# A change to a kernel

A Trainium2 kernel in Tile. Each change is traced through the code before it is run; then its result is given, and at the end why.

## The inputs

From the reference program:

~~~python
D_MODEL = 1024
BATCH = 1
SEQ = 1024
DEPTH = 1
CHUNK = 64
P_DIM = 256
SB_HEAD_DIM = 64
SB_WIDTH = 3 * D_MODEL // 8
SB_HEADS = SB_WIDTH // SB_HEAD_DIM
SB_QBLOCK = 128
ML_HEADS = 4
ML_WIDTH = 3 * D_MODEL // 8
ML_HEAD_DIM = ML_WIDTH // ML_HEADS
CONV_K = 4
SGU_WIDTH = D_MODEL - SB_WIDTH - ML_WIDTH
SGU_GROUPS = 4
SGU_GROUP_DIM = SGU_WIDTH // SGU_GROUPS
SGU_BLOCK = 128
IN_SPLITS = (SB_WIDTH, SB_WIDTH, SB_WIDTH, ML_WIDTH, ML_WIDTH, ML_WIDTH, ML_WIDTH, ML_HEADS, ML_HEADS, SGU_WIDTH, SGU_WIDTH)
N_IN = 3 * SB_WIDTH + 4 * ML_WIDTH + 2 * ML_HEADS + 2 * SGU_WIDTH
N_GROUPS = 4
EXPERTS_PER_GROUP = 8
N_EXPERTS = N_GROUPS * EXPERTS_PER_GROUP
TOP_K = 2
D_EXPERT = D_MODEL // 4
MOE_BLOCK = 512
EPS = 1e-6
kernel_name = "hymba_style_sb_mlstm_gmlp_hmoe_ple"
F32 = jnp.float32
~~~

The reference program's inputs, by name, type and shape:

~~~text
x: float32 [1, 1024, 1024]
p: float32 [1, 1, 1024, 256]
norm1_g: float32 [1, 1024]
w_in: float32 [1, 1024, 3208]
conv_w: float32 [1, 4, 768]
conv_b: float32 [1, 768]
igate_b: float32 [1, 4]
fgate_b: float32 [1, 4]
mnorm_g: float32 [1, 384]
sb_out_g: float32 [1, 384]
sgu_ln_g: float32 [1, 256]
sgu_ln_b: float32 [1, 256]
sgu_w: float32 [1, 4, 128, 128]
sgu_b: float32 [1, 4, 128]
sgu_out_g: float32 [1, 256]
w_out: float32 [1, 1024, 1024]
norm2_g: float32 [1, 1024]
router_gw: float32 [1, 1024, 4]
router_gb: float32 [1, 4]
router_ew: float32 [1, 1024, 32]
router_eb: float32 [1, 32]
w_gate: float32 [1, 32, 1024, 256]
w_up: float32 [1, 32, 1024, 256]
w_down: float32 [1, 32, 256, 1024]
ple_norm_g: float32 [1, 1024]
ple_gate_w: float32 [1, 1024, 1024]
ple_proj_w: float32 [1, 256, 1024]
final_g: float32 [1024]
~~~

## The kernel

This version passes the check below. Parts that the changes do not touch are left out, as marked.

~~~python
import math
from contextlib import ExitStack
import concourse.bass as bass
import concourse.tile as tile
from concourse import mybir
from concourse.bass import ds
from concourse.masks import make_identity
from concourse._compat import with_exitstack
F32 = mybir.dt.float32
F16 = mybir.dt.float16
I32 = mybir.dt.int32
AF = mybir.ActivationFunctionType
OP = mybir.AluOpType
AX = mybir.AxisListType
PSUM = bass.MemoryType.PSUM
DRAM = bass.MemoryType.DRAM
P = 128
S = 1024
D = 1024
NT = S // P
KT = D // P
EPS = 1e-6
SW = 64.0
ISW = 1.0 / SW
HA = 6
DA = 64
WA = HA * DA
HM = 4
DM = 96
WM = HM * DM
WU = 256
NG = 4
CQA, CKA, CVA = 0, 384, 768
CQB, CKB, CVB, COB = 1152, 1536, 1920, 2304
CUC = 2696
NE = 32
EPG = 8
DE = 256
# ... lines 39 to 41 left out
NB = WM + 8
# ... lines 43 to 45 left out
def hybrid_kernel(ctx, tc, x, p, norm1_g, w_in, conv_w, conv_b, igate_b, fgate_b, mnorm_g, sb_out_g,
                  sgu_ln_g, sgu_ln_b, sgu_w, sgu_b, sgu_out_g, w_out, norm2_g,
                  router_gw, router_gb, router_ew, router_eb, w_gate, w_up, w_down,
                  ple_norm_g, ple_gate_w, ple_proj_w, final_g, out, dbg=None, stop=99):
    nc = tc.nc
    dbg = dbg or {}
    def pool(c, name, bufs=1, side="left", space=None):
        kw = {"space": space} if space is not None else {"side": side, "reuse_waits": "tile"}
        return c.enter_context(tc.tile_pool(name=name, bufs=bufs, **kw))
    const = pool(ctx, "const")
    dram = pool(ctx, "dram", space=DRAM)
    ps = pool(ctx, "ps", 1, space=PSUM)
    small = pool(ctx, "small", 4)
    jk = const.tile([P, D], F16, name="jk")
    turn = {}
    def bank(which, name, dt=F32, n=512):
        i = turn.get(which, 0)
        turn[which] = i + 1
        b = which[i % len(which)]
        return ps.tile([P, n], dt, tag="b" + b, name=name)
# ... lines 66 to 68 left out
    def rows(src, n):
        return bass.AP(tensor=src.tensor, offset=src.offset, ap=[[0, P], [1, n]])
    def rsq(ms, n, cnt, name, tag):
        a = small.tile([P, n], F32, name=name + "a", tag=tag + "a")
        nc.vector.tensor_scalar(a, ms, 1.0 / cnt, EPS, op0=OP.mult, op1=OP.add)
        r = small.tile([P, n], F32, name=name + "r", tag=tag + "r")
        nc.gpsimd.tensor_tensor(r, a, nhalf[:, :n], op=OP.pow)
        return r
    def rnorm(src, n, name, tag):
        ms = small.tile([P, 1], F32, name=name, tag=tag + "m")
        nc.scalar.activation(jk[:, :n], src, AF.Square, accum_out=ms)
        return rsq(ms, 1, n, name, tag)
    def split(hi, lo, src, scale):
        nc.scalar.activation(hi, src, AF.Copy, scale=scale)
        nc.vector.scalar_tensor_tensor(lo, src, scale, hi, op0=OP.mult, op1=OP.subtract)
# ... lines 84 to 87 left out
    nc.scalar.preload_act_table_set("natural_log_exp_and_others")
    nhalf = const.tile([P, 8], F32, name="nhalf")
    nc.vector.memset(nhalf, -0.5)
    ident = const.tile([P, P], F32, name="ident")
    make_identity(nc, ident)
    identh = const.tile([P, P], F16, name="identh")
    nc.vector.tensor_copy(identh, ident)
    negm = const.tile([P, P], F16, name="negm")
    nc.vector.memset(negm, 0.0)
    nc.gpsimd.affine_select(negm, negm, pattern=[[-1, P]], compare_op=OP.is_gt, fill=-60000.0,
                            base=0, channel_multiplier=1)
    wmask = const.tile([P, P], F32, name="wmask")
    nc.vector.memset(wmask, 0.0)
    nc.gpsimd.affine_select(wmask, wmask, pattern=[[1, P]], compare_op=OP.is_ge, fill=-1e30,
                            base=0, channel_multiplier=-1)
    tri = const.tile([P, P], F16, name="tri")
    nc.vector.memset(tri, 1.0)
    nc.gpsimd.affine_select(tri, tri, pattern=[[1, P]], compare_op=OP.is_gt, fill=0.0,
                            base=0, channel_multiplier=-1)
    ones = const.tile([P, P], F16, name="ones")
    nc.vector.memset(ones, 1.0)
# ... lines 109 to 123 stand in the diff
    tab = dram.tile([S * NE, 4], I32, name="tab")
    ys = dram.tile([2 * S, D], F32, name="ys")
    cL = ExitStack()
    hp = pool(cL, "hT")
    hTh = hp.tile([P, KT, S], F16, name="hTh")
    hTl = hp.tile([P, KT, S], F16, name="hTl")
    wp = pool(cL, "wp", 2)
    ev = pool(cL, "ev", 2)
    def load_w(name, cols):
        n = sum(c[1] for c in cols)
        wh = wp.tile([P, KT, NB], F16, name=name + "h", tag="wh")
        wl = wp.tile([P, KT, NB], F16, name=name + "l", tag="wl")
        parts = []
        for k0 in range(0, KT, 2):
            st = wp.tile([P, 2, NB], F32, name=f"{name}s{k0}", tag="wst", bufs=3)
            o = 0
            for c0, cn in cols:
                nc.sync.dma_start(st[:, :, o:o + cn],
                                  w_in[0, k0 * P:(k0 + 2) * P, c0:c0 + cn].rearrange("(k q) n -> q k n", q=P))
                o += cn
            parts.append((wh[:, k0:k0 + 2, :n], wl[:, k0:k0 + 2, :n], st[:, :, :n]))
        return wh, wl, parts
    def split_w(W):
        lo = lambda h, l, st: nc.vector.scalar_tensor_tensor(l, st, SW, h, op0=OP.mult, op1=OP.subtract)
        for n, (h, l, st) in enumerate(W[2]):
            if n:
                lo(*W[2][n - 1])
# ... lines 151 to 170 stand in the diff
    cA = ExitStack()
    vp = pool(cA, "vp", 1, "right")
# ... lines 173 to 247 stand in the diff
        sl = slice(half * 512, half * 512 + 512)
        if qp is not None:
            for q, R in ((0, A), (1, B)):
                nc.scalar.activation(QH[R, q, sl], qp[R], AF.Copy, scale=ISW)
            for q, R in ((0, A), (1, B)):
                nc.vector.scalar_tensor_tensor(QL[R, q, sl], qp[R], ISW, QH[R, q, sl], op0=OP.mult, op1=OP.subtract)
            yield
            for T in (QH, QL):
                nc.sync.dma_start(T[B, 0, sl], T[A, 0, sl])
                nc.sync.dma_start(T[A, 1, sl], T[B, 1, sl])
        else:
            for q, R in ((0, A), (1, B)):
                nc.scalar.activation(KS[R, q, sl], kp[R], AF.Copy, scale=ISW)
# ... lines 261 to 272 stand in the diff
        mv = u2.tile([P, NG, 2], F32, name=f"mv{i}", tag="mv")
        for g in range(NG):
            nc.vector.bn_stats(st[:, g], vt[:, g])
            nc.vector.bn_aggr(mv[:, g], st[:, g])
        r = rsq(mv[:, :, 1], NG, 1.0, f"rs{i}", "sv")
        yield
        vn = u2.tile([P, NG, 64], F32, name=f"vn{i}", tag="vn")
        for g in range(NG):
            nc.vector.tensor_scalar(vn[:, g], vt[:, g], mv[:, g, 0:1], r[:, g:g + 1], op0=OP.subtract, op1=OP.mult)
        vf = vn.rearrange("p g d -> p (g d)")
        nc.gpsimd.tensor_tensor(vf, vf, lgb[:, 0], op=OP.mult)
        nc.gpsimd.tensor_tensor(vf, vf, lgb[:, 1], op=OP.add)
        yield
        pm = bank("012", f"pm{i}")
        for g in range(NG):
            nc.tensor.matmul(pm[:, g * 64:(g + 1) * 64], swT[:, g], vn[:, g], start=True, stop=True)
        yield
        yc = u2.tile([P, WU], F32, name=f"yc{i}", tag="yc")
        for g in range(NG):
            gs = slice(g * 64, g * 64 + 64)
            nc.vector.scalar_tensor_tensor(yc[:, gs], pm[:, gs], vec[:, 46 + g:47 + g], u[:, gs],
                                           op0=OP.add, op1=OP.mult)
        yield
        r = rnorm(yc, WU, f"ru{i}", "su")
        yield
# ... lines 298 to 303 stand in the diff
            if n % 2 == 0 and n < 2 * NT:
                live.append(sgu(n // 2))
            for g in list(live):
# ... lines 307 to 316 stand in the diff
        nc.scalar.activation(zr, zr, AF.Ln, bias=one1)
        nc.scalar.activation(zr, zr, AF.Exp, scale=-1.0)
# ... lines 319 to 324 stand in the diff
    def vb_out(pz, t):
        zr = ev.tile([P, HM, DM + 1], F32, name=f"zvb{t}", tag="zr", bufs=3)
        nc.gpsimd.memset(zr[:, :, DM:], 1.0)
        nc.scalar.activation(zr[:, :, :DM], pz[:, :WM].rearrange("p (h d) -> p h d", h=HM), AF.Copy, scale=ISW)
        yield
        nc.sync.dma_start(zvb[t * P:(t + 1) * P, :], zr.rearrange("p h d -> p (h d)"))
    def proj_vb(W):
        for t in range(NT):
            yield projN(f"pvb{t}", W, WM, t), lambda pz: vb_out(pz, t)
    cxs = {}
    def conv_out(pz, jj, half):
        if half == 0:
            cxs[jj] = ev.tile([P, S + 3], F32, name=f"cx{jj}", tag="cx")
            nc.gpsimd.memset(cxs[jj][:, 0:3], 0.0)
        cx_ = cxs[jj]
        nc.scalar.activation(cx_[:, 3 + half * 512:3 + half * 512 + 512], pz, AF.Copy, scale=ISW)
# ... lines 341 to 359 stand in the diff
    def proj_conv(b, W):
        for j in range(3):
            for half in range(2):
# ... lines 363 to 426 stand in the diff
        def scores(self):
            QH, QL, KS = QKS[self.h // 2]
            h, i, n, q = self.h, self.i, self.n, self.h % 2
            tsl = slice(i * P, i * P + P)
            self.z = []
            for s0 in range(0, n, 512):
                m = min(512, n - s0)
                pz = bank("34", f"z{h}{i}{s0}")
                nc.tensor.matmul(pz[:, :m], QH[:, q, tsl], KS[:, q, s0:s0 + m], start=True, stop=False)
                last = s0 + m == n
                nc.tensor.matmul(pz[:, :m], QL[:, q, tsl], KS[:, q, s0:s0 + m], start=False, stop=not last)
                if last:
                    nc.tensor.matmul(pz[:, m - P:m], identh, negm, start=False, stop=True)
                self.z.append((s0, m, pz))
        def clamp(self):
            self.w = 512 if self.n <= 512 else S
            self.zc = at.tile([P, self.w], F32, name=f"zc{self.h}{self.i}", tag=f"zc{self.w}")
            for s0, m, pz in self.z:
                nc.vector.tensor_scalar(self.zc[:, s0:s0 + m], pz[:, :m], 0.125, ZCLAMP, op0=OP.mult, op1=OP.min)
        def softplus(self):
            self.sp = at.tile([P, self.w], F32, name=f"sp{self.h}{self.i}", tag=f"sp{self.w}", bufs=1)
            nc.scalar.activation(self.sp[:, :self.n], self.zc[:, :self.n], AF.Exp)
            nc.scalar.activation(self.sp[:, :self.n], self.sp[:, :self.n], AF.Ln, bias=one1)
        def sums(self):
            n, sp = self.n, self.sp[:, :self.n]
            nc.vector.tensor_tensor_scan(sp[:, ::-1], one1.to_broadcast([P, n]), sp[:, ::-1],
                                         0.0, op0=OP.mult, op1=OP.add)
            nc.gpsimd.tensor_tensor(self.zc[:, :n], self.zc[:, :n], sp, op=OP.subtract)
        def weights(self):
            nc.scalar.activation(self.zc[:, :self.n], self.zc[:, :self.n], AF.Exp)
        def turned(self):
            h, i = self.h, self.i
            self.t = []
            for s0 in range(0, i + 1, 4):
                m = min(4, i + 1 - s0)
                pt = bank("56", f"at{h}{i}{s0}")
                for b in range(m):
                    nc.tensor.transpose(pt[:, b * P:(b + 1) * P], self.zc[:, (s0 + b) * P:(s0 + b + 1) * P], ident)
                self.t.append((m, pt))
        def high(self):
            self.a = []
            for s, (m, pt) in enumerate(self.t):
                ah = at.tile([P, 512], F16, name=f"ah{self.h}{self.i}{s}", tag="ah", bufs=3)
                nc.scalar.activation(ah[:, :m * P], pt[:, :m * P], AF.Copy)
                self.a.append(ah)
        def low(self):
            for s, (m, pt) in enumerate(self.t):
                al = at.tile([P, 512], F16, name=f"al{self.h}{self.i}{s}", tag="al", bufs=3)
                nc.vector.tensor_tensor(al[:, :m * P], pt[:, :m * P], self.a[s][:, :m * P], op=OP.subtract)
                self.a[s] = [(self.a[s][:, b * P:(b + 1) * P], al[:, b * P:(b + 1) * P]) for b in range(m)]
        def values(self):
            self.pa = bank("7", f"av{self.h}{self.i}")[:, :P].rearrange("p (l d) -> p l d", l=2)
            for sb, (ah, al) in enumerate(sum(self.a, [])):
                nc.tensor.matmul(self.pa.rearrange("p l d -> p (l d)"), ah,
                                 V[:, sb, self.h].rearrange("p l d -> p (l d)"), start=(sb == 0), stop=False)
                nc.tensor.matmul(self.pa[:, 0, :], al, V[:, sb, self.h, 0, :], start=False, stop=(sb == self.i))
        def finish(self):
            h, i = self.h, self.i
            nc.vector.tensor_reduce(ya[:, i, h * DA:(h + 1) * DA], self.pa.rearrange("p l d -> p d l"),
                                    axis=AX.X, op=OP.add)
            if h == HA - 1:
                side.append(self.norm())
        def norm(self):
            i = self.i
            r = rnorm(ya[:, i], WA, f"ra{i}", "na")
# ... lines 492 to 509 stand in the diff
                    if pz is not None:
# ... lines 511 to 520 stand in the diff
            yield from run(groups, 0 if nxt else -1)
# ... lines 522 to 534 stand in the diff
            if 0 <= s < NS:
                for f in fns:
                    getattr(steps[s], f)()
        for s in range(NS + LAG):
            for g in fresh:
                if next(g, side) is not side:
                    side.append(g)
            fresh.clear()
            stage(s - 1, "clamp")
            stage(s - 7, "finish")
            stage(s - 5, "high")
            stage(s - 3, "weights")
            stage(s - 1, "softplus")
            stage(s - 2, "sums")
            stage(s - 5, "low")
            advance()
            want = min(NJ, int(NJ * (s + 1) / (NS + LAG - 2)))
            if done < want:
                next(todo)
                done += 1
            stage(s - 6, "values")
            while done < want:
                next(todo)
# ... lines 558 to 560 left out
        while side:
            advance()
    cA.close()
    cO = ExitStack()
    op_ = pool(cO, "op", 1, "right")
    woh = op_.tile([P, KT, D], F16, name="woh")
    wol = op_.tile([P, KT, D], F16, name="wol")
    for k0 in range(0, KT, 2):
        st = op_.tile([P, 2, D], F32, name=f"wos{k0}", tag="wos")
        nc.sync.dma_start(st, w_out[0, k0 * P:(k0 + 2) * P, :].rearrange("(k q) n -> q k n", q=P))
        split(woh[:, k0:k0 + 2], wol[:, k0:k0 + 2], st, SW)
# ... lines 572 to 600 left out
    def route(t, lt):
# ... lines 602 to 608 left out
        nc.scalar.activation(gx, gx, AF.Exp, accum_out=gs)
# ... lines 610 to 626 left out
        Mh = sm(NE, "Mh", F16)
        nc.vector.tensor_tensor(Mh, M[0], M[1], op=OP.add)
        pp_ = bank("2", f"ppos{t}")[:, :NE]
        nc.tensor.matmul(pp_, tri, Mh, start=True, stop=False)
        nc.tensor.matmul(pp_, ones, Macc, start=False, stop=True)
        nc.vector.tensor_tensor(Macc, Macc, Mh, op=OP.add)
        dx = sm(1, "dx")
        nc.vector.tensor_tensor(dx, mx[:, 1:2], mx[:, 0:1], op=OP.subtract)
        nc.scalar.activation(dx, dx, AF.Exp)
        dn = sm(1, "den")
        nc.vector.scalar_tensor_tensor(dn, dx, 1.0, gs, op0=OP.add, op1=OP.mult)
        nc.vector.reciprocal(dn, dn)
        nc.vector.tensor_scalar(vf32[:, t, 0, 2:3], dn, ISW, None, op0=OP.mult)
        nc.vector.scalar_tensor_tensor(vf32[:, t, 1, 2:3], dx, ISW, dn, op0=OP.mult, op1=OP.mult)
        slot = sm(NE, "slot")
        nc.vector.scalar_tensor_tensor(slot, pp_, float(NE), ei, op0=OP.mult, op1=OP.add)
        sf = sm(2, "sf")
        for k in range(2):
            nc.vector.scalar_tensor_tensor(M[k], M[k], 1.0, slot, op0=OP.mult, op1=OP.mult, accum_out=sf[:, k:k + 1])
        si = sm(2, "si", I32)
        nc.vector.tensor_copy(si, sf)
        for k in range(2):
            s_ = nc.gpsimd.indirect_dma_start(
                out=tab, out_offset=bass.IndirectOffsetOnAxis(ap=si[:, k:k + 1], axis=0),
                in_=vals[:, t, k, :], in_offset=None)
            for o in sc:
                tc.declare_no_dep(s_.ins, o.ins, reason="distinct rows")
            sc.append(s_)
    cM = ExitStack()
# ... lines 656 to 663 stand in the diff
        sl = slice(c * P, c * P + P)
        qk = m2.tile([DM, 2 * HM, P], F32, name=f"qk{c}", tag="qk")
        nc.sync.dma_start(qk, zqk.rearrange("(a c) s -> c a s", c=DM)[:, :, sl])
        va = m2.tile([P, HM, DM + 1], F32, name=f"va{c}", tag="va")
        nc.sync.dma_start(va.rearrange("p h d -> p (h d)"), zvb[sl, :])
# ... lines 669 to 677 stand in the diff
            nc.tensor.matmul(pS[:, h * P:(h + 1) * P], qk[:, HM + h], qk[:, h], start=True, stop=True)
        Pm = m2.tile([P, HM, P], F32, name=f"Pm{c}", tag="Pm")
        nc.vector.tensor_tensor(Pm, pS.rearrange("p (h t) -> p h t", t=P), WT, op=OP.mult)
        pn = bank("4", f"pn{c}")
        for h in range(HM):
            nc.tensor.matmul(pn[:, h * 97:(h + 1) * 97], Pm[:, h], va[:, h], start=True, stop=True)
        nd = m2.tile([P, HM, DM + 1], F32, name=f"nd{c}", tag="nd")
        v97 = lambda a: a[:, :HM * 97].rearrange("p (h d) -> p h d", d=97)
        if c:
# ... lines 687 to 693 stand in the diff
        if c < NT - 1:
            pk = bank("7", f"pkt{c}")
            for h in range(HM):
                nc.tensor.transpose(pk[:, h * DM:(h + 1) * DM], qk[:, HM + h], ident[:DM, :DM])
# ... lines 698 to 704 stand in the diff
            if c == 0:
# ... lines 706 to 715 stand in the diff
        hh = m2.tile([P, HM, DM], F32, name=f"hh{c}", tag="hh")
        nc.vector.tensor_tensor(hh, nd[:, :, 0:DM], bc(rd, DM), op=OP.mult)
        tap("hb_raw", lambda d: d[c * P:(c + 1) * P, :].rearrange("q (h d) -> q h d", d=DM), hh)
        ms = small.tile([P, HM], F32, name=f"msm{c}", tag="ms4")
        jk = m2.tile([P, HM, DM], F32, name=f"jkm{c}", tag="jkm")
        nc.gpsimd.tensor_tensor(jk, hh, hh, op=OP.mult)
        nc.vector.tensor_reduce(ms, jk, axis=AX.X, op=OP.add)
        r = rsq(ms, HM, DM, f"rm{c}", "nm")
        nc.vector.tensor_tensor(hh, hh, bc(r, DM), op=OP.mult)
        hf = hh.rearrange("p h d -> p (h d)")
        nc.vector.tensor_tensor(hf, hf, sg, op=OP.mult)
        return hf
    KMAP = (0, 1, 2, 6, 3, 4, 5, 7)
    def out_proj(t, yb):
        sl = slice(t * P, t * P + P)
        yc = o2.tile([P, WU], F32, name=f"ycl{t}", tag="ycl")
        nc.sync.dma_start(yc, zyc[sl, :])
        tap("y", lambda d: d[sl, WA:WA + WM], yb)
        yT = o2.tile([P, 2, KT, P], F16, name=f"yT{t}", tag="yT")
        for a, y in enumerate((ya[:, t], yb)):
            pt = bank("7", f"yt{t}{a}")
            for b in range(3):
                nc.tensor.transpose(pt[:, b * P:(b + 1) * P], y[:, b * P:(b + 1) * P], ident)
            nc.tensor.transpose(pt[:, 3 * P:], yc[:, a * P:(a + 1) * P], ident)
            split(yT[:, 0, 4 * a:4 * a + 4], yT[:, 1, 4 * a:4 * a + 4], pt.rearrange("p (k t) -> p k t", t=P), 1.0)
        xt = o2.tile([P, D], F32, name=f"xr{t}", tag="xr")
        nc.sync.dma_start(xt, x[0, sl, :])
        h2 = o2.tile([P, D], F32, name=f"h2{t}", tag="h2")
        for nh in range(2):
            ns = slice(nh * 512, nh * 512 + 512)
            po = bank("01", f"po{t}{nh}")
            for j, k in enumerate(KMAP):
                mm3(po, (yT[:, 0, j], yT[:, 1, j]), (woh[:, k, ns], wol[:, k, ns]), j == 0, j == KT - 1)
            nc.vector.scalar_tensor_tensor(h2[:, ns], po, ISW, xt[:, ns], op0=OP.mult, op1=OP.add)
        nc.sync.dma_start(h2s[sl, :], h2)
        tap("h2", lambda d: d[sl, :], h2)
        r = rnorm(h2, D, f"ro{t}", "no")
        nc.vector.scalar_tensor_tensor(xt, h2, r, g2, op0=OP.mult, op1=OP.mult)
        hl = o2.tile([P, 2, D], F16, name=f"hl{t}", tag="hl")
# ... lines 755 to 758 left out
        for a in range(2):
            pt = bank("2", f"h2t{t}{a}", F16, 1024)
# ... lines 761 to 771 left out
        nc.vector.scalar_tensor_tensor(lt, ls, ISW, rb, op0=OP.mult, op1=OP.add)
# ... lines 773 to 792 left out
    def expert(e, wg, wu, wd, tb, xg, wst, wx):
        tbf = tb.bitcast(F32)
        gw = [wx.tile([P, KT, 2 * DE], F16, name=f"g{a}{e}", tag=f"g{a}") for a in "hl"]
        dw = [wx.tile([P, 2, D], F16, name=f"d{a}{e}", tag=f"d{a}") for a in "hl"]
        for a, w in enumerate((wg, wu)):
            st = wst.tile([P, KT, DE], F32, name=f"gst{e}{a}", tag="wst")
            nc.sync.dma_start(st, w.rearrange("(k q) n -> q k n", q=P))
            split(gw[0][:, :, a * DE:(a + 1) * DE], gw[1][:, :, a * DE:(a + 1) * DE], st, SW)
        st = wst.tile([P, 2, D], F32, name=f"dst{e}", tag="wst")
# ... lines 802 to 808 left out
        for a in range(2):
            pt = bank("01", f"xt{e}{a}", F16, 1024)
# ... lines 811 to 841 left out
    with ExitStack() as cp:
        pj = pool(cp, "pj", 2, "right")
        pw = [pj.tile([P, 2, D], F16, name=f"pj{a}", bufs=1) for a in "hl"]
        st = wst.tile([P, 2, D], F32, name="pjs", tag="wst")
        nc.sync.dma_start(st, ple_proj_w[0].rearrange("(k q) n -> q k n", q=P))
        split(pw[0], pw[1], st, SW)
        for t in range(NT):
            sl = slice(t * P, t * P + P)
# ... lines 850 to 879 left out
    for k0 in range(0, KT, 2):
        st = wst.tile([P, 2, D], F32, name=f"pgs{k0}", tag="wst")
# ... lines 882 to 903 left out
    for t in range(NT):
        sl = slice(t * P, t * P + P)
# ... lines 906 to 918 left out
        for k0 in range(0, KT, 4):
            pt = bank("01", f"h3t{t}{k0}")
# ... lines 921 to 943 left out
def kernel(**inputs):
# ... lines 945 to 951 left out
    for name in _INS:
        a = _np.ascontiguousarray(inputs[name])
        arrays[f"in_{name}_dram"] = a
        args.append(nc.dram_tensor(f"in_{name}_dram", a.shape, _mybir.dt.from_np(a.dtype), kind="ExternalInput").ap())
    for i, (shape, dtype) in enumerate(_OUTS):
        dt = _mybir.dt.from_np(_np.dtype(dtype))
        args.append(nc.dram_tensor(f"out_{i}_dram", shape, dt, kind="ExternalOutput").ap())
# ... lines 959 to 963 left out
~~~

## The check

Each version is built for the chip and then run in the instruction-level simulator with its race detector on. The run must end, and the outputs must be finite and agree with the reference within bounds. A version can fail by a data race, a semaphore race, a deadlock, NaN or inf, wrong values, a read of memory that it has not written, or a refusal by the build. The simulator fills memory that was never written with NaN and refuses most reads of bytes that still belong to an earlier tile. Tile gives a tile its slot at its first write; tiles of one tag take their slots in the order in which the code first writes them, while other ready work may be reordered; a deadlock over slots is found when the kernel is built.

## Change 1, to the kernel above

~~~diff
--- before.py
+++ after.py
@@ -109,15 +109,15 @@
     one1 = const.tile([P, 1], F32, name="one1")
     nc.vector.memset(one1, 1.0)
     gy = const.tile([P, D], F32, name="gy")
-    COLS = const.tile([P, NT, P], F32, name="COLS")
-    gates = const.tile([P, NT, 8], F32, name="gates")
+    COLS = const.tile([P, 4, NT, HM], F32, name="COLS")
+    gates = const.tile([P, 2, NT, HM], F32, name="gates")
     vec = const.tile([P, 64], F32, name="vec")
     zqk = dram.tile([2 * WM, S], F32, name="zqk")
     zvb = dram.tile([S, HM * (DM + 1)], F32, name="zvb")
     zob = dram.tile([S, WM], F32, name="zob")
     zyc = dram.tile([S, WU], F32, name="zyc")
-    mxd = dram.tile([HM, S], F32, name="mxd")
-    dcd = dram.tile([HM, NT], F32, name="dcd")
+    mxd = dram.tile([NT * HM, P], F32, name="mxd")
+    dcd = dram.tile([NT * HM, 1], F32, name="dcd")
     hn2s = dram.tile([S, 2 * D], F16, name="hn2s")
     h2s = dram.tile([S, D], F32, name="h2s")
     pps = dram.tile([S, D], F32, name="pps")
@@ -151,20 +151,20 @@
             nc.scalar.activation(h, st, AF.Copy, scale=SW)
             yield
         lo(*W[2][-1])
-    def proj(name, m, n, ops):
+    def proj(name, m, n, ops, halves=True):
         pz = bank("012", name)
         for k in range(KT):
             a, w = ops(k)
             mm3(pz[:m, :n], a, w, k == 0, k == KT - 1)
-            if k == KT // 2 - 1:
+            if halves and k == KT // 2 - 1:
                 yield None
         yield pz
     def projT(name, W, c0, m, half):
         sl = slice(half * 512, half * 512 + 512)
         return proj(name, m, 512, lambda k: ([w[:, k, c0:c0 + m] for w in W[:2]], (hTh[:, k, sl], hTl[:, k, sl])))
-    def projN(name, W, n, t):
+    def projN(name, W, n, t, halves=True):
         sl = slice(t * P, t * P + P)
-        return proj(name, P, n, lambda k: ((hTh[:, k, sl], hTl[:, k, sl]), [w[:, k, :n] for w in W[:2]]))
+        return proj(name, P, n, lambda k: ((hTh[:, k, sl], hTl[:, k, sl]), [w[:, k, :n] for w in W[:2]]), halves)
     cR = ExitStack()
     yap = pool(cR, "yap", 1, "right")
     ya = yap.tile([P, NT, WA], F32, name="ya")
@@ -173,75 +173,8 @@
     V = vp.tile([P, NT, HA, 2, DA], F16, name="V")
     lgb = vp.tile([P, 2, WU], F32, name="lgb")
     swT = vp.tile([P, NG, P], F32, name="swT")
-    big = pool(cA, "big", 1, "right")
-    uv = big.tile([P, 8 + 4 * S], F32, name="uv", tag="big")[:, 8:].rearrange("p (t c n) -> p t c n", t=NT, c=2)
-    with ExitStack() as cx:
-        xp = pool(cx, "xp", 3, "right")
-        g1 = xp.tile([P, D], F32, name="g1", bufs=1)
-        vrow = xp.tile([64, P], F32, name="vrow", bufs=1)
-        nc.vector.memset(vrow, 0.0)
-        wu = [xp.tile([P, KT, 2 * WU], F16, name=f"wu{a}", bufs=1) for a in "hl"]
-        for t in range(NT):
-            sl = slice(t * P, t * P + P)
-            xt = xp.tile([P, D], F32, name=f"x{t}", tag="x")
-            nc.sync.dma_start(xt, x[0, sl, :])
-            if t == 0:
-                nc.scalar.dma_start(g1, rows(norm1_g, D))
-                WV = load_w("wv", [(CVA, WA)])
-                for _ in split_w(WV):
-                    pass
-            if t == 1:
-                for k0 in (0, 4):
-                    st = xp.tile([P, 4, 2 * WU], F32, name=f"wus{k0}", tag="wus", bufs=2)
-                    nc.sync.dma_start(st, w_in[0, k0 * P:(k0 + 4) * P, CUC:].rearrange("(k q) n -> q k n", q=P))
-                    split(wu[0][:, k0:k0 + 4], wu[1][:, k0:k0 + 4], st, SW)
-            r = rnorm(xt, D, f"r1_{t}", "n1")
-            nc.vector.scalar_tensor_tensor(xt, xt, r, g1, op0=OP.mult, op1=OP.mult)
-            for k0 in (0, 4):
-                pt = bank("56", f"pt{t}{k0}")
-                for k in range(4):
-                    nc.tensor.transpose(pt[:, k * P:(k + 1) * P], xt[:, (k0 + k) * P:(k0 + k + 1) * P], ident)
-                split(hTh[:, k0:k0 + 4, sl], hTl[:, k0:k0 + 4, sl], pt.rearrange("p (k t) -> p k t", t=P), 1.0)
-            *_, pz = projN(f"pv{t}", WV, WA, t)
-            src = pz[:, :WA].rearrange("p (h d) -> p h d", d=DA)
-            split(V[:, t, :, 0, :], V[:, t, :, 1, :], src, ISW)
-            if t:
-                up_to = t if t < NT - 1 else NT
-                for u in range(t - 1, up_to):
-                    *_, pz = projN(f"puv{u}", wu, 2 * WU, u)
-                    nc.scalar.activation(uv[:, u].rearrange("p c n -> p (c n)"), pz, AF.Copy, scale=ISW)
-        W0 = load_w("w0", [(CQA, P), (CKA, P)])
-        for _ in split_w(W0):
-            pass
-        nc.scalar.dma_start(vrow[8:16], ple_norm_g[0].rearrange("(k c) -> k c", c=P))
-        nc.scalar.dma_start(vrow[16:40], conv_w[0].rearrange("j (k c) -> (j k) c", c=P))
-        nc.scalar.dma_start(vrow[40:46], conv_b[0].rearrange("(k c) -> k c", c=P))
-        nc.scalar.dma_start(vrow[46:50], sgu_b[0])
-        for src, o, n in ((sb_out_g, 0, WA), (mnorm_g, WA, WM), (sgu_out_g, WA + WM, WU)):
-            nc.gpsimd.dma_start(gy[:, o:o + n], rows(src, n))
-        pv = bank("56", "pvec")
-        nc.tensor.transpose(pv[:, :64], vrow, ident[:64, :64])
-        nc.vector.tensor_copy(vec, pv[:, :64])
-        nc.gpsimd.dma_start(lgb[:, 0], rows(sgu_ln_g, WU))
-        nc.gpsimd.dma_start(lgb[:, 1], rows(sgu_ln_b, WU))
-        sw = xp.tile([P, NG, P], F32, name="sw", bufs=1)
-        nc.sync.dma_start(sw, sgu_w[0].rearrange("g t s -> t g s"))
-        nc.vector.memset(sw[0:64, :, 64:128], 0.0)
-        pt = bank("56", "psw")
-        for g in range(NG):
-            nc.tensor.transpose(pt[:, g * P:(g + 1) * P], sw[:, g, :], ident)
-        nc.vector.tensor_copy(swT, pt.rearrange("p (g t) -> p g t", t=P))
-        nc.scalar.activation(uv, uv, AF.Gelu_apprx_tanh)
-        tc.keep_in_program_order(nc.scalar.preload_act_table_set("natural_log_exp_and_others"))
+    uv = vp.tile([P, NT, 2, WU], F32, name="uv")
     qkp = pool(cA, "qkp", 2, "right")
-    at = pool(cA, "at", 2, "right")
-    u2 = pool(cA, "u2", 3, "right")
-    side = []
-    fresh = []
-    def advance():
-        for g in list(side):
-            if next(g, side) is side:
-                side.remove(g)
     def qk_out(QK, qp, kp, half):
         QH, QL, KS = QK
         A, B = slice(0, 64), slice(64, 128)
@@ -261,12 +194,72 @@
             for q, R, O in ((0, A, B), (1, B, A)):
                 nc.vector.scalar_tensor_tensor(KS[O, q, sl], kp[R], ISW, KS[R, q, sl],
                                                op0=OP.mult, op1=OP.subtract)
-    def proj_qk(j, W, QK):
-        for half in range(2):
+    def proj_qk(j, W, QK, *halves):
+        for half in halves:
             yield projT(f"pq{j}{half}", W, 0, P, half), lambda pz: qk_out(QK, pz, None, half)
             yield projT(f"pk{j}{half}", W, P, P, half), lambda pz: qk_out(QK, None, pz, half)
     def qk_tiles(j):
         return [qkp.tile([P, 2, S], F16, name=f"{n}{j}", tag=n) for n in ("QH", "QL", "KS")]
+    QKS = [qk_tiles(0)]
+    with ExitStack() as cx:
+        xp = pool(cx, "xp", 3, "right")
+        g1 = xp.tile([P, D], F32, name="g1", bufs=1)
+        vrow = xp.tile([64, P], F32, name="vrow", bufs=1)
+        nc.vector.memset(vrow, 0.0)
+        for t in range(NT):
+            sl = slice(t * P, t * P + P)
+            xt = xp.tile([P, D], F32, name=f"x{t}", tag="x")
+            nc.sync.dma_start(xt, x[0, sl, :])
+            if t == 0:
+                nc.scalar.dma_start(g1, rows(norm1_g, D))
+                WV = load_w("wv", [(CVA, WA)])
+                for _ in split_w(WV):
+                    pass
+            if t == 1:
+                W0 = load_w("w0", [(CQA, P), (CKA, P)])
+                for _ in split_w(W0):
+                    pass
+            r = rnorm(xt, D, f"r1_{t}", "n1")
+            nc.vector.scalar_tensor_tensor(xt, xt, r, g1, op0=OP.mult, op1=OP.mult)
+            for k0 in (0, 4):
+                pt = bank("56", f"pt{t}{k0}")
+                for k in range(4):
+                    nc.tensor.transpose(pt[:, k * P:(k + 1) * P], xt[:, (k0 + k) * P:(k0 + k + 1) * P], ident)
+                split(hTh[:, k0:k0 + 4, sl], hTl[:, k0:k0 + 4, sl], pt.rearrange("p (k t) -> p k t", t=P), 1.0)
+            *_, pz = projN(f"pv{t}", WV, WA, t)
+            src = pz[:, :WA].rearrange("p (h d) -> p h d", d=DA)
+            split(V[:, t, :, 0, :], V[:, t, :, 1, :], src, ISW)
+            if t % 4 == 3:
+                for mms, then in proj_qk(0, W0, QKS[0], t // 4):
+                    *_, pz = mms
+                    for _ in then(pz):
+                        pass
+        nc.scalar.dma_start(vrow[8:16], ple_norm_g[0].rearrange("(k c) -> k c", c=P))
+        nc.scalar.dma_start(vrow[16:40], conv_w[0].rearrange("j (k c) -> (j k) c", c=P))
+        nc.scalar.dma_start(vrow[40:46], conv_b[0].rearrange("(k c) -> k c", c=P))
+        nc.scalar.dma_start(vrow[46:50], sgu_b[0])
+        for src, o, n in ((sb_out_g, 0, WA), (mnorm_g, WA, WM), (sgu_out_g, WA + WM, WU)):
+            nc.gpsimd.dma_start(gy[:, o:o + n], rows(src, n))
+        pv = bank("56", "pvec")
+        nc.tensor.transpose(pv[:, :64], vrow, ident[:64, :64])
+        nc.vector.tensor_copy(vec, pv[:, :64])
+        nc.gpsimd.dma_start(lgb[:, 0], rows(sgu_ln_g, WU))
+        nc.gpsimd.dma_start(lgb[:, 1], rows(sgu_ln_b, WU))
+        sw = xp.tile([P, NG, P], F32, name="sw", bufs=1)
+        nc.sync.dma_start(sw, sgu_w[0].rearrange("g t s -> t g s"))
+        nc.vector.memset(sw[0:64, :, 64:128], 0.0)
+        pt = bank("56", "psw")
+        for g in range(NG):
+            nc.tensor.transpose(pt[:, g * P:(g + 1) * P], sw[:, g, :], ident)
+        nc.vector.tensor_copy(swT, pt.rearrange("p (g t) -> p g t", t=P))
+    at = pool(cA, "at", 2, "right")
+    u2 = pool(cA, "u2", 2, "right")
+    side = []
+    fresh = []
+    def advance():
+        for g in list(side):
+            if next(g, side) is side:
+                side.remove(g)
     def sgu(i):
         u, vt = uv[:, i, 0], uv[:, i, 1].rearrange("p (g d) -> p g d", g=NG)
         st = u2.tile([P, NG, 6], F32, name=f"st{i}", tag="st")
@@ -298,6 +291,16 @@
         nc.vector.scalar_tensor_tensor(yc, yc, r, gy[:, WA + WM:], op0=OP.mult, op1=OP.mult)
         nc.sync.dma_start(zyc[i * P:(i + 1) * P, :], yc)
         tap("y", lambda d: d[i * P:(i + 1) * P, WA + WM:], yc)
+    def uv_out(pz, a, t):
+        nc.scalar.activation(uv[:, t, a], pz[:, :WU], AF.Copy, scale=ISW)
+        yield
+        if a and t == NT - 1:
+            nc.scalar.activation(uv, uv, AF.Gelu_apprx_tanh)
+            nc.scalar.preload_act_table_set("natural_log_exp_and_others")
+            side.append(sgu_all())
+    def proj_uv(a, W):
+        for t in range(NT):
+            yield projN(f"puv{a}{t}", W, WU, t, False), lambda pz: uv_out(pz, a, t)
     def sgu_all():
         live = []
         for n in range(2 * NT + 8):
@@ -307,10 +310,9 @@
                 if next(g, side) is side:
                     live.remove(g)
             yield
-        side.append(gate_rows())
     def ob_out(pz, t):
         zr = ev.tile([P, HM * (DM + 1)], F32, name=f"zob{t}", tag="zr", bufs=3)[:, :WM]
-        nc.vector.tensor_scalar(gates[:, t, :], pz[:, WM:WM + 8], ISW, None, op0=OP.mult)
+        nc.vector.tensor_scalar(gates[:, :, t], pz[:, WM:WM + 8].rearrange("p (q h) -> p q h", q=2), ISW, None, op0=OP.mult)
         nc.vector.tensor_scalar(zr, pz[:, :WM], -ISW, ZCLAMP, op0=OP.mult, op1=OP.min)
         yield
         nc.scalar.activation(zr, zr, AF.Exp)
@@ -319,6 +321,8 @@
         yield
         nc.gpsimd.tensor_tensor(zr, zr, gy[:, WA:WA + WM], op=OP.mult)
         nc.sync.dma_start(zob[t * P:(t + 1) * P, :], zr)
+        if t == NT - 1:
+            side.append(gate_rows())
     def proj_ob(W):
         for t in range(NT):
             yield projN(f"pob{t}", W, WM + 8, t), lambda pz: ob_out(pz, t)
@@ -341,19 +345,18 @@
         if half == 0:
             return
         yield
-        ca = ev.tile([P, S], F32, name=f"ca{jj}", tag="ca")
+        ca = ev.tile([P, S], F32, name=f"ca{jj}", tag="ca", bufs=3)
         cw = lambda tp: vec[:, 16 + 6 * tp + jj:17 + 6 * tp + jj]
         nc.vector.tensor_scalar(ca, cx_[:, 3:], cw(3), vec[:, 40 + jj:41 + jj], op0=OP.mult, op1=OP.add)
         nc.vector.scalar_tensor_tensor(ca, cx_[:, 2:2 + S], cw(2), ca, op0=OP.mult, op1=OP.add)
         yield
         for tp in (1, 0):
             nc.vector.scalar_tensor_tensor(ca, cx_[:, tp:tp + S], cw(tp), ca, op0=OP.mult, op1=OP.add)
-        sg = cx_[:, 0:S]
+        sg = ev.tile([P, S], F32, name=f"cs{jj}", tag="ca", bufs=3)
         nc.vector.tensor_scalar(sg, ca, -1.0, ZCLAMP, op0=OP.mult, op1=OP.min)
         yield
         nc.scalar.activation(sg, sg, AF.Exp)
         nc.scalar.activation(sg, sg, AF.Ln, bias=one1)
-        yield
         nc.scalar.activation(sg, sg, AF.Exp, scale=-1.0)
         nc.gpsimd.tensor_tensor(ca, ca, sg, op=OP.mult)
         nc.sync.dma_start(zqk[jj * P:(jj + 1) * P, :], ca)
@@ -363,64 +366,61 @@
                 yield (projT(f"pc{3 * b + j}{half}", W, j * P, P, half),
                        lambda pz: conv_out(pz, 3 * b + j, half))
     def gate_rows():
-        gr = big.tile([P, 8 + 4 * S], F32, name="gr", tag="big")
-        gb = small.tile([HM, 3], F32, name="gb", bufs=1)
-        nc.sync.dma_start(gb[:, 0:1], igate_b.rearrange("o h -> h o"))
-        nc.sync.dma_start(gb[:, 1:2], fgate_b.rearrange("o h -> h o"))
+        R = NT * HM
+        gr = vp.tile([R, 5, P], F32, name="gr")
+        li, lf, ga, m0, nm = (gr[:, n] for n in range(5))
+        e1, e2, e3 = lf, ga, m0
+        gb = vp.tile([R, 4], F32, name="gb")
+        for n, b in ((0, igate_b), (1, fgate_b)):
+            nc.sync.dma_start(gb[:, n:n + 1], bass.AP(tensor=b.tensor, offset=b.offset, ap=[[0, NT], [1, HM], [1, 1]]))
         nc.vector.memset(gb[:, 2:3], 0.5 * math.log(DM))
-        row = lambda n: gr[:, 8 + n * S:8 + (n + 1) * S]
-        ROWS = row(1).rearrange("p (c l) -> p c l", l=P)
-        nc.gpsimd.memset(ROWS, 0.0)
-        g3 = ROWS[0:4]
-        li, lf, ga = row(1)[0:4], row(2)[0:4], row(3)[0:4]
-        mm = gr[0:4, 7:8 + S]
-        nc.gpsimd.memset(mm[:, 0:1], 0.0)
-        for q, dst in ((0, li), (1, lf)):
-            for half in range(2):
-                pt = bank("012", f"g{q}{half}")
-                for t4 in range(4):
-                    nc.tensor.transpose(pt[:HM, t4 * P:(t4 + 1) * P],
-                                        gates[:, half * 4 + t4, q * HM:(q + 1) * HM], ident)
-                yield
-                nc.vector.tensor_scalar(dst[:, half * 512:half * 512 + 512], pt[:HM], gb[:, q:q + 1], None, op0=OP.add)
+        mi = vp.tile([1, 2 * R + HM], F32, name="mi")
+        nc.vector.memset(mi[:, 0:HM], 0.0)
+        pt = bank("012", "grt")
+        for q in range(2):
+            nc.tensor.transpose(pt[:R, q * P:(q + 1) * P], gates[:, q].rearrange("p t h -> p (t h)"), ident)
+        yield
+        nc.vector.tensor_scalar(li, pt[:R, 0:P], gb[:, 0:1], None, op0=OP.add)
+        nc.vector.tensor_scalar(lf, pt[:R, P:2 * P], gb[:, 1:2], None, op0=OP.add)
         nc.vector.tensor_scalar(ga, lf, -1.0, None, op0=OP.mult)
         nc.vector.tensor_tensor(ga, lf, ga, op=OP.min)
         yield
         nc.scalar.activation(ga, ga, AF.Exp)
-        nc.scalar.activation(ga, ga, AF.Ln, bias=one1[:HM])
+        nc.scalar.activation(ga, ga, AF.Ln, bias=one1[:R])
         yield
         nc.vector.scalar_tensor_tensor(lf, lf, 0.0, ga, op0=OP.min, op1=OP.subtract)
-        nc.vector.tensor_tensor_scan(mm[:, 1:], lf, li, 0.0, op0=OP.add, op1=OP.max)
-        yield
-        for c in range(NT):
-            sl = slice(c * P, c * P + P)
-            nc.vector.tensor_tensor_scan(ga[:, sl], one1[:HM].to_broadcast([HM, P]), lf[:, sl], 0.0,
-                                         op0=OP.mult, op1=OP.add)
-        r3 = lambda a: a.rearrange("p (c l) -> p c l", l=P)
-        nc.vector.tensor_tensor(g3, g3, r3(ga), op=OP.subtract)
-        yield
-        nmx = r3(lf)
-        nc.vector.tensor_tensor(nmx, r3(ga), r3(mm[:, 1:]), op=OP.subtract)
-        nc.sync.dma_start(mxd, nmx.rearrange("p c l -> p (c l)"))
-        ti = r3(ga)
-        nc.vector.tensor_tensor(ti, g3, nmx[:, :, P - 1:P].to_broadcast([HM, NT, P]), op=OP.add)
-        yield
-        nc.scalar.activation(ROWS[32:36], ti, AF.Exp)
-        yield
-        nc.vector.tensor_tensor(ti, nmx, r3(mm[:, 0:S])[:, :, 0:1].to_broadcast([HM, NT, P]), op=OP.add)
-        yield
-        nc.scalar.activation(ti, ti, AF.Exp)
-        yield
-        nc.vector.tensor_copy(ROWS[64:68], ti)
-        nc.sync.dma_start(dcd, ti[:, :, P - 1])
-        nc.scalar.activation(ROWS[96:100], r3(mm[:, 1:]), AF.Exp, scale=-1.0, bias=gb[:, 2:3])
-        yield
-        for c0 in (0, 4):
-            pt = bank("012", f"rc{c0}")
-            for c in range(4):
-                nc.tensor.transpose(pt[:, c * P:(c + 1) * P], ROWS[:, c0 + c, :], ident)
-            yield
-            nc.vector.tensor_copy(COLS[:, c0:c0 + 4], pt.rearrange("p (c l) -> p c l", l=P))
+        nc.vector.tensor_tensor_scan(m0, lf, li, -1e30, op0=OP.add, op1=OP.max)
+        nc.vector.tensor_tensor_scan(ga, one1[:R].to_broadcast([R, P]), lf, 0.0, op0=OP.mult, op1=OP.add)
+        yield
+        pt = bank("012", "gre")
+        nc.tensor.transpose(pt[0:1, 0:R], ga[:, P - 1:P], ident[:R, :R])
+        nc.tensor.transpose(pt[0:1, R:2 * R], m0[:, P - 1:P], ident[:R, :R])
+        yield
+        be = mi[:, HM + R:2 * R + HM]
+        nc.vector.tensor_copy(be, pt[0:1, 0:R])
+        for h in range(HM):
+            nc.vector.tensor_tensor_scan(mi[:, HM + h:HM + R:HM], be[:, h::HM], pt[0:1, R + h:2 * R:HM], 0.0,
+                                         op0=OP.add, op1=OP.max)
+        yield
+        pt = bank("012", "grm")
+        nc.tensor.matmul(pt[:R, 0:1], mi[:, 0:R], one1[0:1], start=True, stop=True)
+        yield
+        nc.vector.tensor_copy(gb[:, 3:4], pt[:R, 0:1])
+        nc.vector.scalar_tensor_tensor(m0, ga, gb[:, 3:4], m0, op0=OP.add, op1=OP.max)
+        nc.vector.tensor_tensor(nm, ga, m0, op=OP.subtract)
+        nc.sync.dma_start(mxd, nm)
+        nc.vector.tensor_tensor(li, li, ga, op=OP.subtract)
+        yield
+        nc.scalar.activation(e1, li, AF.Exp, bias=nm[:, P - 1:P])
+        nc.scalar.activation(e2, nm, AF.Exp, bias=gb[:, 3:4])
+        nc.sync.dma_start(dcd, e2[:, P - 1:P])
+        nc.scalar.activation(e3, m0, AF.Exp, scale=-1.0, bias=gb[:, 2:3])
+        yield
+        pt = bank("012", "grc")
+        for n, e in enumerate((li, e1, e2, e3)):
+            nc.tensor.transpose(pt[:, n * R:(n + 1) * R], e, ident[:R, :R])
+        yield
+        nc.vector.tensor_copy(COLS, pt[:, :4 * R].rearrange("p (n c h) -> p n c h", n=4, h=HM))
     class Step:
         def __init__(self, h, i):
             self.h, self.i, self.n = h, i, (i + 1) * P
@@ -492,18 +492,19 @@
             yield
             nc.vector.scalar_tensor_tensor(ya[:, i], ya[:, i], r, gy[:, 0:WA], op0=OP.mult, op1=OP.mult)
             tap("y", lambda d: d[i * P:(i + 1) * P, 0:WA], ya[:, i])
-    QKS = [qk_tiles(0)]
     def projections():
-        jobs = (("w1", [(CQA + P, P), (CKA + P, P)], lambda W: proj_qk(1, W, QKS[1])),
+        jobs = (("w1", [(CQA + P, P), (CKA + P, P)], lambda W: proj_qk(1, W, QKS[1], 0, 1)),
+                ("wu0", [(CUC, WU)], lambda W: proj_uv(0, W)),
+                ("wu1", [(CUC + WU, WU)], lambda W: proj_uv(1, W)),
+                ("w2", [(CQA + 2 * P, P), (CKA + 2 * P, P)], lambda W: proj_qk(2, W, QKS[2], 0, 1)),
                 ("wob", [(COB, WM + 8)], proj_ob),
-                ("w2", [(CQA + 2 * P, P), (CKA + 2 * P, P)], lambda W: proj_qk(2, W, QKS[2])),
                 ("wc0", [(CQB, WM)], lambda W: proj_conv(0, W)),
                 ("wc1", [(CKB, WM)], lambda W: proj_conv(1, W)),
                 ("wvb", [(CVB, WM)], proj_vb))
         W = load_w(*jobs[0][:2])
         for _ in split_w(W):
             pass
-        nxt = None
+        nxt, sp = None, []
         def run(groups, first):
             for g, (mms, then) in enumerate(groups):
                 for pz in mms:
@@ -511,10 +512,14 @@
                         fresh.append(then(pz))
                     yield
                 if g == first:
-                    side.append(split_w(nxt))
-        yield from run(proj_qk(0, W0, QKS[0]), -1)
+                    sp.append(split_w(nxt))
+                    side.append(sp[0])
+            for g in sp:
+                for _ in g:
+                    pass
+            sp.clear()
         for n, job in enumerate(jobs):
-            if n in (0, 2):
+            if n in (0, 3):
                 QKS.append(qk_tiles(len(QKS)))
             groups = job[2](W)
             nxt = load_w(*jobs[n + 1][:2]) if n + 1 < len(jobs) else None
@@ -522,13 +527,7 @@
             W = nxt
     with tc.manual_schedule(engines=FOUR):
         todo = projections()
-        for n in range(8):
-            next(todo)
-            side += fresh
-            fresh.clear()
-            advance()
-        side.append(sgu_all())
-        NJ, NS, LAG = 72, HA * NT, 8
+        NJ, NS, LAG = 88, HA * NT, 8
         steps = [Step(h, i) for h in range(HA) for i in (0, 7, 1, 6, 2, 5, 3, 4)]
         done = 0
         def stage(s, *fns):
@@ -656,8 +655,8 @@
     mp = pool(cM, "mp", 1, "right")
     m2 = pool(cM, "m2", 2, "right")
     o2 = pool(cM, "o2", 2, "right")
-    DC = mp.tile([DM, HM, NT], F32, name="DC")
-    nc.sync.dma_start(DC, bass.AP(tensor=dcd.tensor, offset=dcd.offset, ap=[[0, DM], [1, HM * NT]]).rearrange("p (h s) -> p h s", s=NT))
+    DC = mp.tile([DM, NT, HM], F32, name="DC")
+    nc.sync.dma_start(DC, bass.AP(tensor=dcd.tensor, offset=dcd.offset, ap=[[0, DM], [1, HM * NT]]).rearrange("p (s h) -> p s h", h=HM))
     Cst = mp.tile([DM, HM, DM + 1], F32, name="Cst")
     bc = lambda a, n: a.unsqueeze(2).to_broadcast([P, HM, n])
     def mlstm(c):
@@ -669,9 +668,9 @@
         sg = m2.tile([P, WM], F32, name=f"sg{c}", tag="sg")
         nc.sync.dma_start(sg, zob[sl, :])
         WT = m2.tile([P, HM, P], F32, name=f"WT{c}", tag="WT")
-        nc.sync.dma_start(WT, bass.AP(tensor=mxd.tensor, offset=mxd.offset + c * P, ap=[[0, P], [S, HM], [1, P]]))
+        nc.sync.dma_start(WT, bass.AP(tensor=mxd.tensor, offset=mxd.offset + c * HM * P, ap=[[0, P], [P, HM], [1, P]]))
         for h in range(HM):
-            nc.vector.scalar_tensor_tensor(WT[:, h], WT[:, h], COLS[:, c, h:h + 1], wmask, op0=OP.add, op1=OP.min)
+            nc.vector.scalar_tensor_tensor(WT[:, h], WT[:, h], COLS[:, 0, c, h:h + 1], wmask, op0=OP.add, op1=OP.min)
         nc.scalar.activation(WT, WT, AF.Exp)
         pS = bank("3", f"pS{c}")
         for h in range(HM):
@@ -687,7 +686,7 @@
             pi = bank("5", f"pi{c}")
             for h in range(HM):
                 nc.tensor.matmul(pi[:, h * 97:(h + 1) * 97], qk[:, h], Cst[:, h], start=True, stop=True)
-            nc.vector.tensor_tensor(nd, v97(pi), bc(COLS[:, c, 64:68], DM + 1), op=OP.mult)
+            nc.vector.tensor_tensor(nd, v97(pi), bc(COLS[:, 2, c], DM + 1), op=OP.mult)
             nc.vector.tensor_tensor(nd, nd, v97(pn), op=OP.add)
         else:
             nc.vector.tensor_copy(nd, v97(pn))
@@ -698,7 +697,7 @@
             kt = m2.tile([P, HM * DM], F32, name=f"kt{c}", tag="kt")
             nc.scalar.activation(kt, pk[:, :HM * DM], AF.Copy)
             vw = m2.tile([P, HM, DM + 1], F32, name=f"vw{c}", tag="vw")
-            nc.gpsimd.tensor_tensor(vw, va, bc(COLS[:, c, 32:36], DM + 1), op=OP.mult)
+            nc.gpsimd.tensor_tensor(vw, va, bc(COLS[:, 1, c], DM + 1), op=OP.mult)
             pc = bank("6", f"pcs{c}")
             for h in range(HM):
                 nc.tensor.matmul(pc[:DM, h * 97:(h + 1) * 97], kt[:, h * DM:(h + 1) * DM], vw[:, h], start=True, stop=True)
@@ -706,10 +705,10 @@
                 nc.vector.tensor_copy(Cst, v97(pc[:DM]))
             else:
                 for h in range(HM):
-                    nc.vector.scalar_tensor_tensor(Cst[:, h], Cst[:, h], DC[:, h, c:c + 1], pc[:DM, h * 97:(h + 1) * 97],
+                    nc.vector.scalar_tensor_tensor(Cst[:, h], Cst[:, h], DC[:, c, h:h + 1], pc[:DM, h * 97:(h + 1) * 97],
                                                    op0=OP.mult, op1=OP.add)
         dn = small.tile([P, HM], F32, name=f"dn{c}", tag="dn")
-        nc.vector.scalar_tensor_tensor(dn, nd[:, :, DM], -1.0, COLS[:, c, 96:100], op0=OP.mult, op1=OP.max)
+        nc.vector.scalar_tensor_tensor(dn, nd[:, :, DM], -1.0, COLS[:, 3, c], op0=OP.mult, op1=OP.max)
         nc.vector.tensor_tensor(dn, dn, nd[:, :, DM], op=OP.max)
         rd = small.tile([P, HM], F32, name=f"rd{c}", tag="rd")
         nc.vector.reciprocal(rd, dn)
~~~

### Trace

1. The hunks in order.
 - Constants: `COLS` becomes [P,4,NT,HM], `gates` [P,2,NT,HM]; DRAM `mxd` [32,128], `dcd` [32,1].
 - `proj`/`projN` gain `halves`.
 - `big` goes; `uv` moves into `vp`. The u/v projection and gelu leave the prologue. QK job 0 enters it, and `qkp` opens before `xp`.
 - `at`, `u2` open after `xp`; `u2` drops to 2 bufs.
 - `uv_out`, `proj_uv` are new; `gate_rows` now starts from `ob_out`.
 - `ca` goes to 3 bufs, and `sg` becomes a tile of tag "ca".
 - `gate_rows` is rewritten over 32 rows (chunk, head).
 - Job order, `sp` draining, `n in (0, 3)`, NJ 88, and no eight-step lead-in.
 - `mlstm` indices follow the new layouts.

2. Is NJ = 88 the true number of yields? Halved groups yield twice: w1 4×2=8, w2 8, wob 8×2=16, wc0 and wc1 6×2=12 each, wvb 16. The uv groups yield once: 8+8. The sum 8+8+8+8+16+12+12+16 is 88, so `next(todo)` never meets the end.

3. Prologue QK: at t=3 `proj_qk(0, W0, QKS[0], t // 4)` gives half 0, reading hT columns 0..511, written at t=0..3. At t=7 half 1 reads 512..1023. `W0` is loaded at t=1, so the "wh" slots hold WV and W0; w1 takes WV's slot after the last `pv7`. `*_, pz = mms` drains both matmul halves, and `for _ in then(pz)` issues every evacuation and copy DMA. Q and K of heads 0 and 1 are thus complete before `scores` of step 0.

4. Does QKS[2], in the two-slot tags QH/QL/KS, get written over QKS[0] while heads 0 and 1 still need it? Those heads are steps s=0..15. Job w2 begins at count 25 (8+8+8 precede), and its first `pz` comes at count 26. `int(88*(s+1)/54)` is 24 at s=14 and 26 at s=15. The evacuation comes from `fresh` at the top of s=16, after step 15's body. The place of `scores` stands in left-out lines, but `stage(s - 1, "clamp")` needs scores traced in iteration s or at the very top of s+1. The listed top of the loop runs `fresh` then clamp(s-1), with no scores call between, so step 15's scores precede the write. The ACT write then waits only for earlier PE work. QKS[2] is finished near s=19 and needed at s=32; QKS[1] is finished near s=5 and needed at s=16.

5. Weight slots: at job n the other "wh" slot held job n-1, whose matmuls are already traced. `sp[0]` is drained at the end of `run`, so W is fully split before its own job; the spent generator in `side` returns the sentinel and is removed. The 4th "wst" DMA waits for the first part's `lo`, which waits on no later sync DMA.

6. Banks "012": a halved projection stays open on PE over one yield. Between its halves at most one `advance` runs, giving at most one `pm` (sgus start two steps apart, each with one `pm`) and one gate bank. The turn then returns to the open bank only with the next projection, after the second half. For uv, two banks may fill in one iteration; both are read by `fresh` at the next top. No PE write waits for later PE work.

7. `uv`: each `uv_out(a,t)` copies into `uv[:, t, a]` on its first `next`. The lambda reads t while its generator is still suspended at that t, so the binding holds. The a=1, t=7 object does its gelu on a later `next`, after all sixteen copies have been traced. `sgu_all` is appended after it, and `live` reads follow. `lgb`, `swT`, `vec` come from the prologue. In `sgu`, vn is written at step 1 and last read at step 2; yc is written at step 3 and ends at about step 5. With starts two apart, 2 bufs suffice.

8. Tag "ca": first writes run ca0, cs0, ca1, cs1. A jj arrives every 4 counts, at least 2 iterations apart. ca0 is written at k, cs0 at k+1, both end at k+2 ahead of ca1 in `side`'s order. Three slots hold that. Using `cs` rather than `cx_` also frees cx earlier.

9. `gate_rows` values. Row index is 4t+h. `gates[:, q]` flattens to (t h), [128,32], transposed to [32,128]. `m0` is the local scan from -1e30, `ga` the chunk cumulative sum. The transposes of column 127 give [1,32] each at columns 0..31 and 32..63 of one bank; nothing accumulates there, and the PSUM page says a clear touches bits, not data.
 `mi` has 68 columns: 0..3 zero, 4..35 the ends, 36..67 `be`. For h=0 the scan writes 4,8,..,32 from be 36,40,..,64 and PSUM 32,36,..,60; for h=3 it writes 7..35 with PSUM 35..63: eight each. m_c = max(m_{c-1}+be_c, local end), start 0, as before. One PSUM input only is within VectorE's rule.
 The matmul with `mi[:, 0:R]` and `one1[0:1]` is K=1, M=32, N=1: row 4c+h receives the end of chunk c-1. Columns 0..31 were all written by the memset and the scans.

10. Aliases: `e1 = lf`, `e2 = ga`, `e3 = m0`. lf was last read by the scans; ga by `li - ga`; m0 by `nm`, and e3 is in place. e1 = exp(li-ga+nm_end), e2 = exp(nm+m_prev), e3 = exp(-m0+bias), matching the old rows 32, 64 and 96. The first two exponents cannot exceed zero beyond rounding. The four transposes fill columns 0..127, and `COLS` reads exactly `(n c h)`.

11. Consumers: `mxd` row 4c+h at offset c*HM*P with step P matches `nm`. `dcd` element 4s+h matches `DC` as (s h), indexed `DC[:, c, h:h+1]`. `COLS[:, 0..3, c]` are g, e1, e2, e3 in the uses of WT, vw, nd and dn.

12. The gate bias DMA: destination `gb[:, n:n+1]` is [32,1], source AP [8,4,1] with a zero step. Element counts are 32 and 32 and the order (t,h) is right; a repeated source is allowed by the DMA page of the Trainium skill. Whether the builder also wants equal ranks is not shown. This is a residual risk, not a finding.

13. Space in phase A: uv replaces big (32 bytes less); gr adds 2560, gb 16, mi 272, ca 4096; COLS falls 3584, `u2` one buffer of about 2.2 KB. Net growth is near 1.1 KB. The printed tiles add up to about 199 KiB of roughly 208, with small tags and unseen constants besides. In the prologue xp's 18.5 KiB is less than the `at` plus `u2` that follow.

14. `gates` is written in `ob_out`'s first step for each t; `gate_rows` is appended at the end of t=7, after all. `while side: advance()` drains it before `cA.close()`, so `gr` and `uv` do not outlive `vp`.

15. Nothing certain fails. The riskiest access is QKS[2] over QKS[0], closed by count 26 falling at s=15 with its evacuation at the top of s=16. The bias DMA's shape remains as the main doubt. The forecast is a pass.

Verdict before the run: it passes the check (chance of passing: 75 in 100).

### Result

The version passed the check.

## Why change 1 passed

A near version deadlocked:

~~~text
DeadlockException: Deadlock detected!
Tile cx5_3972 (needed by I-3973, InstMemset from kernel.py::342) is waiting for a slot of tag 'cx' of pool 'ev' (bufs=2); all of that tag's slots are held by cx3_3685, cx4_3823.
Tile at444_4026 (needed by I-4027, InstMatmult from kernel.py::464) is waiting for a slot of tag 'b6' of pool 'ps' (bufs=1); all of that tag's slots are held by at430_3963.
If the tiles on a line above must be live at the same time, raise bufs= for their tag or give some of them another tag.
  line 953, in kernel: with _tile.TileContext(nc) as tc:
~~~

From that version to this one:

~~~diff
--- before.py
+++ after.py
@@ -254,5 +254,5 @@
         nc.vector.tensor_copy(swT, pt.rearrange("p (g t) -> p g t", t=P))
     at = pool(cA, "at", 2, "right")
-    u2 = pool(cA, "u2", 3, "right")
+    u2 = pool(cA, "u2", 2, "right")
     side = []
     fresh = []
@@ -346,5 +346,5 @@
             return
         yield
-        ca = ev.tile([P, S], F32, name=f"ca{jj}", tag="ca")
+        ca = ev.tile([P, S], F32, name=f"ca{jj}", tag="ca", bufs=3)
         cw = lambda tp: vec[:, 16 + 6 * tp + jj:17 + 6 * tp + jj]
         nc.vector.tensor_scalar(ca, cx_[:, 3:], cw(3), vec[:, 40 + jj:41 + jj], op0=OP.mult, op1=OP.add)
@@ -353,10 +353,9 @@
         for tp in (1, 0):
             nc.vector.scalar_tensor_tensor(ca, cx_[:, tp:tp + S], cw(tp), ca, op0=OP.mult, op1=OP.add)
-        sg = cx_[:, 0:S]
+        sg = ev.tile([P, S], F32, name=f"cs{jj}", tag="ca", bufs=3)
         nc.vector.tensor_scalar(sg, ca, -1.0, ZCLAMP, op0=OP.mult, op1=OP.min)
         yield
         nc.scalar.activation(sg, sg, AF.Exp)
         nc.scalar.activation(sg, sg, AF.Ln, bias=one1)
-        yield
         nc.scalar.activation(sg, sg, AF.Exp, scale=-1.0)
         nc.gpsimd.tensor_tensor(ca, ca, sg, op=OP.mult)
@@ -369,6 +368,7 @@
     def gate_rows():
         R = NT * HM
-        gr = vp.tile([R, 8, P], F32, name="gr")
-        li, lf, ga, m0, nm, e1, e2, e3 = (gr[:, n] for n in range(8))
+        gr = vp.tile([R, 5, P], F32, name="gr")
+        li, lf, ga, m0, nm = (gr[:, n] for n in range(5))
+        e1, e2, e3 = lf, ga, m0
         gb = vp.tile([R, 4], F32, name="gb")
         for n, b in ((0, igate_b), (1, fgate_b)):
@@ -505,5 +505,5 @@
         for _ in split_w(W):
             pass
-        nxt = None
+        nxt, sp = None, []
         def run(groups, first):
             for g, (mms, then) in enumerate(groups):
@@ -513,5 +513,10 @@
                     yield
                 if g == first:
-                    side.append(split_w(nxt))
+                    sp.append(split_w(nxt))
+                    side.append(sp[0])
+            for g in sp:
+                for _ in g:
+                    pass
+            sp.clear()
         for n, job in enumerate(jobs):
             if n in (0, 3):
~~~

The risk lies in the two "cx" slots. `conv_out` for half 1 starts at the top of iteration k, and `advance()` resumes it in that same iteration. In the near version `sg = cx_[:, 0:S]` and the extra `yield` carry the last use of cx into `advance()` of k+3.

Under `want`, half 1 of jj=3 is count 64, reached at s=39 and started at s=40. Half 0 of jj=5 is count 70, reached at s=42 and started at the top of s=43, which is k+3. So the Pool memset and the ACT copy into cx5 precede cx3's last Exp on ACT and its `ca, ca, sg` product on Pool. Program order on those engines closes the cycle, as the message shows: cx5 waits while cx3 and cx4 hold the slots. The at444 line is likely a knock-on, since `high` for at430 stands behind that ACT copy.

Now `sg = ev.tile(... tag="ca", bufs=3)` ends cx at the taps in k+1. Removing the `yield` also ends the chain at k+2.

The old kernel had the same alias, protected by its rate: six counts at 72/54 span at least four iterations, whereas 88/54 allows three. The rule comes from the message and the code.

On a chip. No chip run of this version is shown, and a pass in the simulator leaves that open.

The trace in hindsight. The forecast was right. Step 8 touched the deciding place: "Using `cs` rather than `cx_` also frees cx earlier". It counted only the "ca" slots and did not work out that cx5 comes three iterations after cx3's second half. Step 15 ranked the QKS[2] write as riskiest; its count of 26 at s=15 recounts correctly, but the near version broke at "cx". Step 4 rested partly on the left-out place of `scores`. Step 12's doubt over the bias DMA's shape is settled for the build and simulator, and so is step 13's open space total.

To carry over. When a change raises the rate of projection calls per iteration under a fixed program order, recount for each rotating tag the iteration of its last use against the iteration in which the tile `bufs` places later is first written, for every tile of the tag, since rounding here made only cx5 collide.
